# A change to a kernel

A Trainium2 kernel in Tile for eight cores. Each change is traced through the code before it is run; then its result is given, and at the end why.

## The inputs

From the reference program:

~~~python
D_MODEL = 1024
BATCH = 1
SEQ = 1024
DEPTH = 2
N_HEADS = 16
N_KV_HEADS = 4
HEAD_DIM = 64
GROUP = N_HEADS // N_KV_HEADS
ATTN_WIDTH = N_HEADS * HEAD_DIM
KV_WIDTH = N_KV_HEADS * HEAD_DIM
WINDOW = 128
BLOCK = 128
ATTN_IN = 2 * ATTN_WIDTH + 2 * KV_WIDTH
POOL_WIDTH = D_MODEL
POOL_WINDOWS = (2, 4, 8, 16)
N_POOL_GROUPS = len(POOL_WINDOWS)
POOL_GC = POOL_WIDTH // N_POOL_GROUPS
POOL_IN = 2 * POOL_WIDTH
N_MIXERS = 2
N_A = (DEPTH + 1) // 2
N_B = DEPTH // 2
EPS = 1e-6
DEPTH_2 = 1
GRID_W = 64
N_META = 16
NA_HEADS = 8
NA_HEAD_DIM = 64
NA_WIDTH = NA_HEADS * NA_HEAD_DIM
NA_WIN_H = 8
NA_WIN_W = 16
HG_HEADS = 4
HG_DK = 128
HG_DV = 128
HG_KDIM = HG_HEADS * HG_DK
HG_VDIM = HG_HEADS * HG_DV
HG_CHUNK = 16
D_FF = 4 * D_MODEL
IN_SPLIT = (NA_WIDTH, NA_WIDTH, NA_WIDTH,
            HG_KDIM, HG_KDIM, HG_KDIM, HG_VDIM, HG_VDIM,
            D_MODEL, D_MODEL)
IN_COLS = sum(IN_SPLIT)
_drawn_inputs = setup_float32
def setup_float32(seed=0):
    out = dict(first_inputs(seed))
    for name, value in second_inputs(seed + 1).items():
        if name != "x":
            out[name + "_2"] = value
    return out
def setup_float32(seed=0):
    import zlib
    import numpy as np
    out = dict(_drawn_inputs(seed))
    spreads = {}
    factors = {'attn_sinks': 8.0, 'hg_norm_2': 3.246, 'na_rpb_2': 8.0, 'hg_lb_logits_2': 3.477}
    for name, (base, spread) in spreads.items():
        noise = np.random.default_rng([zlib.crc32(name.encode()), seed]).standard_normal(out[name].shape)
        drawn = base * np.exp(spread * noise) if base else spread * noise
        out[name] = __import__('jax').numpy.asarray(drawn.astype(out[name].dtype))
    for name, factor in factors.items():
        out[name] = (out[name] * factor).astype(out[name].dtype)
    return out
def setup_inputs():
    return {k: jnp.asarray(v).astype(jnp.bfloat16) for k, v in setup_float32(0).items()}
~~~

## The kernel

This version passes the check below. Parts that the changes do not touch are left out, as marked.

~~~python
import ml_dtypes
import numpy as np
import concourse.bass as bass
import concourse.tile as tile
from concourse import mybir
from concourse.kernels.custom_comms.mesh import (
    tile_mesh_allgather_device,
    tile_mesh_alltoall_device,
)
from concourse.kernels.custom_comms.operand import get_peer_info
from concourse.libnrt import (
    TRN2_NUM_CORES_PER_NODE,
    PhysicalAddress,
    logical_to_physical_core_id,
)
BF = mybir.dt.bfloat16
F32 = mybir.dt.float32
U16 = mybir.dt.uint16
ACT = mybir.ActivationFunctionType
ALU = mybir.AluOpType
AX = mybir.AxisListType
G = [list(range(8))]
EPS = 1e-6
NEG = -1e30
NRING = 10
T2 = 17
T4 = 9
LEVELS = (1, 2, 4, 8, 16, 32, 64)
def input_shard_spec():
    return {}
# ... lines 31 to 75 left out
        same = (i // (2 * h)) == (j // (2 * h))
# ... lines 77 to 85 left out
def kernel(tc, ins, outs):
    nc = tc.nc
    v, s, pe, gp, sy = nc.vector, nc.scalar, nc.tensor, nc.gpsimd, nc.sync
    C = {k: nc.inline_tensor(a, name="cst_" + k) for k, a in _consts().items()}
    pid = nc.partition_id()
    lo, hi = slice(0, 64), slice(64, 128)
    import contextlib
    with contextlib.ExitStack() as ctx:
        P = lambda name, bufs: ctx.enter_context(tc.sbuf_pool(name=name, bufs=bufs))
# ... lines 95 to 99 left out
        psumt = ctx.enter_context(tc.psum_pool(name="psumt", bufs=2))
        dpool = ctx.enter_context(tc.tile_pool(name="dram", bufs=1, space=bass.MemoryType.DRAM))
        ctx.enter_context(nc.allow_non_contiguous_dma(reason="per-core columns and small tables"))
        ctx.enter_context(tc.manual_schedule())
        def mm_bank():
            return psum.tile([128, 512], F32, name="mm", tag="mm")
        def tr_bank():
            return psumt.tile([128, 1024], BF, name="tr", tag="tr")
        def t2(name, shape=(128, 8, 128), dt=BF):
            return ap.tile(list(shape), dt, name=name, tag="t2", bufs=T2)
        def t4(name, shape=(128, 1024), dt=F32):
            return ap.tile(list(shape), dt, name=name, tag="t4", bufs=T4)
        def wtile():
            return wp.tile([128, 8, 512], BF, name="w", tag="w")
        def kpn(src, p=128):
            return src.rearrange("(k p) n -> p k n", p=p)
        def wload(src, c0, n=512):
            t = wtile()
            sy.dma_start(out=t[:, :, :n], in_=kpn(src[:, c0 : c0 + n]))
            return t
        X = ins["x"][0]
# ... lines 121 to 123 left out
        mhalf = cp.tile([128, 4], F32, name="mhalf")
        gp.memset(mhalf[:], -0.5)
        warm = cp.tile([128, 4], F32, name="warm")
        s.activation(warm[:], mhalf[:], ACT.Tanh)
        ident = cp.tile([128, 128], BF, name="ident")
        s.dma_start(out=ident[:], in_=C["ident"][:])
        zt = ap.tile([23, 64], BF, name="zt")
        gp.memset(zt[:], 0.0)
        s.dma_start(out=zt[4:19, 17:48], in_=ins["na_rpb_2"][0, bass.ds(pid, 1)].rearrange("o a b -> (o a) b"))
        rows = cp.tile([44, 128], BF, name="rows")
        s.dma_start(out=rows[0:16], in_=ins["norm_g"][:].rearrange("i (k p) -> (i k) p", p=128))
        swa = cp.tile([128, 512], BF, name="swa")
# ... lines 136 to 139 left out
        parity = cp.tile([128, 2], F32, name="parity")
        s.dma_start(out=parity[:], in_=C["par"][bass.ds(pid, 1)].rearrange("o p n -> (o p) n"))
        CT = dpool.tile([3, 16, 23, 32], BF, name="CT")
        def row_load(i, vec):
            n = 4 if i == 5 else 8
            sy.dma_start(out=rows[8 * i : 8 * i + n], in_=vec.rearrange("(k p) -> k p", p=128))
        W1 = ins["attn_w_in"][0]
        W2 = ins["pool_w_in"][0]
        WI = ins["w_in_2"][0]
        w_q = [wload(W1, 0)]
        w_kv = wload(W1, 1024)
        sink = cp.tile([128, 16], BF, name="sink")
# ... lines 152 to 159 left out
        bands = cp.tile([128, 4, 128], BF, name="bands")
        sy.dma_start(out=bands[:], in_=C["bands"][bass.ds(pid, 1)].rearrange("o p g n -> (o p) g n"))
        halo = cp.tile([128, 4, 16], BF, name="halo")
# ... lines 163 to 166 left out
        lbl = ap.tile([128, 2], BF, name="lbl")
# ... lines 168 to 175 left out
        fg = cp.tile([128, 1024], BF, name="fg")
        sy.dma_start(out=fg[:], in_=ins["final_g"][:].partition_broadcast(128))
        w_o2 = [wload(ins["pool_w_out"][0], 0), wload(ins["pool_w_out"][0], 512)]
        nab = cp.tile([128, 6, 384], BF, name="nab")
        def bias_rows(hh):
            for rl in range(8):
                d0 = 4 + rl - 4 * hh
                gp.dma_start(
                    out=nab[rl * 16 : rl * 16 + 16, hh * 3 : hh * 3 + 3, :].rearrange("p c (a b) -> p c a b", a=12),
                    in_=CT[:, :, d0 : d0 + 12, :].rearrange("c p a b -> p c a b"),
                )
        gT = cp.tile([128, 44], F32, name="gT")
        gcol = {}
        def put_gcol(r0, r1, names):
            tb = tr_bank()
            pe.transpose(tb[:, 0:r1], rows[0:r1], ident[0:r1, 0:r1])
            v.tensor_copy(gT[:, r0:r1], tb[:, r0:r1])
            for i, name in enumerate(names):
                gcol[name] = gT[:, r0 + 8 * i : r0 + 8 * i + (4 if name == "hg" else 8)]
        def sq(parts, n=128, eng="s"):
            ss = sp.tile([128, 2], F32, name="ss", tag="ss", bufs=4)
            for i, a in enumerate(parts):
                junk = sp.tile([128, 1024], BF, name="junk", tag="junk", bufs=1)
                w = a.shape[-1]
                if eng == "s":
                    s.activation(junk[:n, 0:w], a, ACT.Square, scale=1.0 / 32, accum_out=ss[:n, i : i + 1])
                else:
                    v.scalar_tensor_tensor(junk[:n, 0:w], a, 1.0 / 1024, a, ALU.mult, ALU.mult, accum_out=ss[:n, i : i + 1])
            return ss
        def rstd(ss, n=128, parts=2):
            if parts == 1:
                v.tensor_scalar(ss[:n, 0:1], ss[:n, 0:1], EPS, None, ALU.add)
            else:
                v.tensor_scalar(ss[:n, 0:1], ss[:n, 0:1], ss[:n, 1:2], EPS, ALU.add, ALU.add)
            if parts == 3:
                v.tensor_tensor(ss[:n, 0:1], ss[:n, 0:1], ss[:n, 2:3], ALU.add)
            r = sp.tile([128, 1], F32, name="r", tag="r", bufs=4)
            gp.tensor_tensor(r[:n], ss[:n, 0:1], mhalf[:n, 0:1], ALU.pow)
            return r
        halves = [slice(0, 512), slice(512, 1024)]
        def to_T(src, r, gname, out3, n=128, split=True):
            h = scaled(src, r, n, split)
            transposed(h, gname, out3, n)
        def scaled(src, r, n=128, split=True):
            h = sp.tile([128, 1024], BF, name="h", tag="h", bufs=2)
            v.tensor_scalar(h[:n, halves[0]], src[:, halves[0]], r[:n], None, ALU.mult)
            if split:
                s.activation(h[:n, halves[1]], src[:, halves[1]], ACT.Copy, scale=r[:n])
            else:
                v.tensor_scalar(h[:n, halves[1]], src[:, halves[1]], r[:n], None, ALU.mult)
            return h
        def transposed(h, gname, out3, n=128):
            tbs = [tr_bank(), tr_bank()]
            for k in range(8):
                pe.transpose(tbs[k // 4][:, (k % 4) * n : (k % 4) * n + n], h[:n, k * 128 : (k + 1) * 128], ident[:n, :n])
            for i in range(2 if n < 128 else 1):
                v.tensor_tensor(
                    out3[:, 4 * i : 4 * i + 4], tbs[i][:, 0 : 4 * n].rearrange("p (k n) -> p k n", k=4),
                    gcol[gname][:, 4 * i : 4 * i + 4, None].to_broadcast([128, 4, n]), ALU.mult,
                )
            if n == 128:
                for k in range(4):
                    s.activation(out3[:, 4 + k], tbs[1][:, k * n : k * n + n], ACT.Copy, scale=gcol[gname][:, 4 + k : 5 + k])
        def silu2(dst, src, n=512):
            th = sp.tile([128, 512], F32, name="th", tag="th", bufs=2)
            s.activation(th[:, :n], src, ACT.Tanh, scale=0.5)
            v.scalar_tensor_tensor(dst, th[:, :n], 1.0, src, ALU.add, ALU.mult)
        hT = t4("hT", (128, 8, 256), BF)
        def square(src, dst):
            junk = sp.tile([128, 1024], BF, name="junk", tag="junk", bufs=1)
            s.activation(junk[:, 0 : src.shape[-1]], src, ACT.Square, scale=1.0 / 32, accum_out=dst)
        def sq2(x):
            ss = sp.tile([128, 2], F32, name="ss", tag="ss", bufs=4)
            square(x[:, halves[0]], ss[:, 0:1])
            junk2 = sp.tile([128, 512], F32, name="junk2", tag="th", bufs=2)
            v.scalar_tensor_tensor(junk2[:], x[:, halves[1]], 1.0 / 1024, x[:, halves[1]], ALU.mult, ALU.mult, accum_out=ss[:, 1:2])
            return ss
# ... lines 253 to 266 left out
        qT, szT, yT = t2("qT"), t2("szT"), t2("yT")
        flat = lambda t: t.rearrange("p j n -> p (j n)")
        def proj_T(w, hx):
            b = mm_bank()
            for j in range(4):
                for k in range(8):
                    pe.matmul(b[:, j * 128 : j * 128 + 128], w[:, k, j * 128 : j * 128 + 128], hx[:, k, :], start=k == 0, stop=k == 7)
            return b
        hO = hT[:, :, 128:256]
        def q_evac(c, b):
            s.activation(flat(qT[:, 4 * c : 4 * c + 4, :]), b[:], ACT.Copy, scale=0.125)
        nsink = cp.tile([128, 16], F32, name="nsink")
        v.tensor_scalar(nsink[:], sink[:], -1.0, None, ALU.mult)
        st = {}
        def att_m(u):
            c, two = divmod(u, 2)
            ll = slice(64 * two, 64 * two + 64)
            nm = sp.tile([128, 4], F32, name="nm", tag="nm")
            hs = nsink[:].rearrange("p (c j t) -> p c t j", c=2, t=2)[:, c, two]
            banks = []
            for jp in range(2):
# ... lines 288 to 298 left out
            es = sp.tile([128, 4], F32, name="es", tag="es")
            v.tensor_tensor(es[:], nm[:], hs, ALU.subtract)
            st[u] = banks, nm, es
        def att_e(u):
            banks, nm, es = st[u]
            pr = sp.tile([128, 4, 256], BF, name="pr", tag="pr", bufs=2)
            den = sp.tile([128, 4], F32, name="den", tag="den")
            for i in range(4):
                s.activation(pr[:, i], banks[i // 2][:, (i % 2) * 256 : (i % 2) * 256 + 256], ACT.Exp, bias=nm[:, i : i + 1], accum_out=den[:, i : i + 1])
            s.activation(es[:], es[:], ACT.Exp)
            st[u] = pr, den, es
        def att_n(u):
            pr, den, es = st[u]
            v.tensor_tensor(den[:], den[:], es[:], ALU.add)
            rd = sp.tile([128, 4], F32, name="rd", tag="rd")
            v.reciprocal(rd[:], den[:])
            for j in range(4):
                v.tensor_scalar(pr[:, j], pr[:, j], rd[:, j : j + 1], None, ALU.mult)
        def att_t(u):
            pr = st[u][0]
            tb = tr_bank()
            for j in range(4):
                for b in range(2):
                    pe.transpose(tb[:, (2 * j + b) * 128 : (2 * j + b) * 128 + 128], pr[:, j, b * 128 : b * 128 + 128], ident[:])
            pts = sp.tile([128, 1024], BF, name="pts", tag="pts", bufs=2)
            v.tensor_copy(pts[:], tb[:])
            st[u] = pts
        def att_o(u):
            c, two = divmod(u, 2)
            pts = st[u]
            if two == 0:
                st["ob"] = mm_bank()
            ob = st["ob"]
            for j in range(4):
                kv = (4 * c + j) // 2
                for b in range(2):
                    o = (2 * j + b) * 128
                    pe.matmul(
                        ob[64 * two : 64 * two + 64, j * 128 : j * 128 + 128], vt[:, b, kv * 64 : kv * 64 + 64], pts[:, o : o + 128],
                        start=b == 0, stop=b == 1, skip_group_check=True,
                    )
        def att_y(c):
            v.scalar_tensor_tensor(flat(yT[:, 4 * c : 4 * c + 4, :]), st["ob"][:], 0.5, flat(szT[:, 4 * c : 4 * c + 4, :]), ALU.mult, ALU.mult)
        qb = proj_T(w_q[0], hO)
        kTs = [ap.tile([128, 2, 256], BF, name=f"kT{i}", tag="t2", bufs=T2) for i in range(2)]
        for c in range(2):
            kb = mm_bank()
            for k in range(8):
                pe.matmul(kb[:, 0:256], w_kv[:, k, c * 128 : c * 128 + 128], hT[:, k, :], start=k == 0, stop=k == 7)
            cpy = (s.copy, v.tensor_copy)[c]
            for par, src in enumerate((lo, hi)):
                cpy(kTs[c][lo, par], kb[src, 0:256])
                cpy(kTs[c][hi, par], kb[src, 0:256])
        q_evac(0, qb)
        att_m(0)
# ... lines 354 to 384 left out
        PC = [(0, slice(0, 512)), (1, slice(512, 768)), (1, slice(768, 1024))]
        def cols_mm(xT, w, ks, banks, i):
            n, cs = PC[i]
            o = slice(cs.start - 512 * n, cs.stop - 512 * n)
            for k in ks:
                pe.matmul(banks[i][:, o], xT[:, k, :], w[n][:, k, o], start=k == 0, stop=k == 7)
            return i, cs, banks[i][:, o]
        def first_half(xT, w):
            banks = [mm_bank() for _ in PC]
            for i in range(3):
                cols_mm(xT, w, range(4), banks, i)
            return banks
        def second_half(xT, w, banks):
            for i in range(3):
                yield cols_mm(xT, w, range(4, 8), banks, i)
# ... lines 400 to 407 left out
        ss_x1 = sp.tile([128, 4], F32, name="ss_x1", tag="ss1")
# ... lines 409 to 414 left out
        lb = ap.tile([128, 4], F32, name="lb")
# ... lines 416 to 424 left out
        for n in range(2):
            b = mm_bank()
            for k in range(8):
                pe.matmul(b[:], h1T[:, k, :], w_u[n][:, k, :], start=k == 0, stop=k == 7)
            (s.copy, v.tensor_copy)[n](u[:, halves[n]], b[:])
        amT = ap.tile([128, 8, 16], BF, name="amT")
        uh = t2("uh", (128, 1024))
# ... lines 432 to 435 left out
        def after(d, trigger):
            tc.add_manual_dep(
                d.ins, trigger.ins.name,
                mybir.DependencyInfo(mybir.DependencyClass.Sync, mybir.DependencyReason.DATA),
                reason="the gather goes first",
            )
        wtp = ap.tile([128, 8, 768], BF, name="wtp", tag="t12", bufs=1)
        for dst, src, n in (
            (128, 2048, 64), (192, 2560, 64),
            (256, 1536, 64), (320, 1024, 64),
            (0, 0, 64), (64, 512, 64),
        ):
            d = sy.dma_start(out=wtp[:, :, dst : dst + n], in_=kpn(WI[:, bass.ds(pid * 64 + src, n)]))
            after(d, halo_trig)
        sy.dma_start(out=wtp[:, :, 384:512], in_=kpn(WI[:, bass.ds((pid // 2) * 128 + 3072, 128)]))
# ... lines 451 to 456 left out
        jrev = cp.tile([128, 128], BF, name="jrev")
        sy.dma_start(out=jrev[:], in_=C["jrev"][:])
        lvl = cp.tile([128, 11, 32], U16, name="lvl")
        sy.dma_start(out=lvl[:], in_=C["lvl"][:])
        nfg = cp.tile([128, 1024], BF, name="nfg")
# ... lines 462 to 465 left out
        for c in range(2):
            spz = t2("spz", (128, 4, 128))
            zb = proj_T(w_pz[c], h1T)
            if c == 0:
# ... lines 470 to 472 left out
                for ct in range(8):
                    pe.matmul(pb4[ct // 4][:, ct % 4, :], u[:, ct * 128 : ct * 128 + 128], bands[:, ct // 2, :], start=True, stop=True)
                s.copy(pT[:, 0:4, 16:], pb4[0][:, :, 16:])
                v.tensor_copy(pT[:, 4:8, 16:], pb4[1][:, :, 16:])
                hh16 = sp.tile([128, 8, 16], F32, name="hh16", tag="hh16", bufs=1)
# ... lines 478 to 496 left out
        ss1 = sp.tile([128, 4], F32, name="ss1", tag="ss1")
        ss2 = sp.tile([128, 4], F32, name="ss2", tag="ss2")
# ... lines 499 to 509 left out
        ra = sp.tile([128, 1], F32, name="ra", tag="ra")
        gp.tensor_tensor(ra[:], ss2[:, 0:1], mhalf[:, 0:1], ALU.pow)
        rx = sp.tile([128, 1], F32, name="rx", tag="rx")
        gp.tensor_tensor(rx[:], ss1[:, 0:1], mhalf[:, 0:1], ALU.pow)
        aT = t2("aT")
        to_T(y2[:], ra, "nx", aT[:])
# ... lines 516 to 528 left out
        NT = 1040
        u_ = t4("u_", (128, NT))
        nak = t2("nak", (64, NT))
        ivm = ap.tile([16, 128], BF, name="ivm")
        nvm2 = ap.tile([128, 128], BF, name="nvm2")
        gp.memset(nvm2[:], 0.0)
        prs = [ap.tile([128, 512], BF, name=f"prn{i}") for i in range(3)]
        for i in range(3):
            gp.memset(prs[i][:, 400:512], 0.0)
        b = mm_bank()
        for t in range(2):
            for k in range(8):
                pe.matmul(b[:, t * 16 : t * 16 + 16], wtp[:, k, t * 128 : t * 128 + 128], amT[:, k, :], start=k == 0, stop=k == 7)
        v.tensor_copy(nak[:, 0:16], b[hi, 0:16])
        s.activation(u_[:, 0:16], b[:, 16:32], ACT.Tanh, scale=0.5)
        b = mm_bank()
        for k in range(8):
            pe.matmul(b[0:16, 0:192], amT[:, k, :], wtp[:, k, 320:512], start=k == 0, stop=k == 7)
        for t in range(2):
            v.tensor_scalar(nvm2[0:16, 64 * t : 64 * t + 64], b[0:16, 0:64], parity[0:16, t : t + 1], None, ALU.mult)
        v.tensor_copy(ivm[:], b[0:16, 64:192])
        v.tensor_tensor(nab[:], nab[:], namv, ALU.add)
        first = []
        def wload2(out, src):
            h = out.shape[1] // 2
            d = sy.dma_start(out=out[:, 0:h], in_=src[:, 0:h])
            sy.dma_start(out=out[:, h:], in_=src[:, h:])
            if not first:
                after(d, trig)
                first.append(d)
        def full(src, c0):
            t = wtile()
            wload2(t[:], kpn(src[:, c0 : c0 + 512]))
            return t
        rows4 = lambda t: t[:].rearrange("p a b -> p (a b)").rearrange("p (k n) -> p k n", k=4)
        w_hg = wtile()
        wload2(rows4(w_hg), kpn(ins["w_hg_out_2"][0]))
# ... lines 566 to 576 left out
        def tp(m0, half):
            b = mm_bank()
            for k in range(8):
                pe.matmul(b[:], wtp[:, k, m0 : m0 + 128], aTp[k // 2][:, 4 * half : 4 * half + 4, k % 2, :], start=k == 0, stop=k == 7)
            return b
# ... lines 582 to 585 left out
        lb_, c_, lbc, nc_ = (lb[:, i : i + 1] for i in range(4))
        gp.memset(Sx[hi, 0:16], 0.0)
        gp.memset(Px[lo, 0:16], 0.0)
        bq = [mm_bank(), mm_bank()]
        for kp in range(4):
# ... lines 591 to 594 left out
        for half in range(2):
            th = sp.tile([128, 512], F32, name="th", tag="th", bufs=2)
            s.activation(th[lo], bq[half][lo, :], ACT.Tanh, scale=0.5)
            ths.append(th)
        tots = {1: F}
        def tot_of(h):
            n0 = 0 if h <= 8 else 16
            tot = tots[h]
            tv = tot[:, n0 // h :].rearrange("p (b two) -> p b two", two=2) if h > 1 else tot[:].rearrange("p (b two) -> p b two", two=2)
            return tv
        def next_tot(h):
            tv = tot_of(h)
            nb = tv.shape[1]
            nt = ap.tile([128, nb], F32, name=f"tot{h}")
            v.tensor_tensor(nt[:, :, None], tv[:, :, 0:1], tv[:, :, 1:2], ALU.mult)
            tots[2 * h] = nt
        def nv_windows(half):
            b3 = bq[half][hi, :].rearrange("p (a r c) -> p a r c", r=4, c=64)
            for g in range(4):
                s.copy(nvw[half][hi, :, g], b3[:, :, :, W0[g] : W0[g] + 32])
        for half in range(2):
            cs = halves[half]
            v.scalar_tensor_tensor(qq[lo, cs], ths[half][lo], 1.0, bq[half][lo, :], ALU.add, ALU.mult)
            gp.tensor_copy(qq[hi, cs], qq[lo, cs])
        nv_windows(0)
        for half in range(2):
            cs = halves[half]
            c0 = 16 + 512 * half
            zs = slice(0 if half == 0 else c0, c0 + 512)
            ps = slice(c0, c0 + 512)
            bz = tp(128, half)
            s.activation(u_[:, ps], bz[:], ACT.Tanh, scale=0.5)
            v.tensor_scalar(F[:, zs], u_[:, zs], lb[:, 1:2], lb[:, 2:3], ALU.mult, ALU.add)
            gp.tensor_tensor(Px[lo, ps], qq[lo, cs], F[lo, ps], ALU.mult)
            s.activation(Px[hi, zs], u_[hi, zs], ACT.Identity, scale=lb[hi, 3:4], bias=lb[hi, 1:2])
            v.tensor_tensor(Sx[hi, ps], qq[hi, cs], F[hi, ps], ALU.mult)
            v.tensor_scalar(Sx[lo, zs], u_[lo, zs], lb[lo, 3:4], lb[lo, 1:2], ALU.mult, ALU.add)
            if half == 0:
                nv_windows(1)
        next_tot(1)
        q3 = qq[:].rearrange("p (c t) -> p c t", c=8)
        k3 = kk[:].rearrange("p (c t) -> p c t", c=8)
        def kk_copy():
            s.activation(kk[:], u_[:, 16:], ACT.Identity, scale=lb[:, 3:4], bias=lb[:, 1:2])
        def qk(half):
            lev["qk", half] = tp(0, half)
        def qk_out(half):
            cs = halves[half]
            b = lev["qk", half]
            s.activation(
                naq[:, cs].rearrange("p (g r c) -> p r g c", g=4, r=8),
                b[lo, :].rearrange("p (r g c) -> p r g c", g=4, r=8), ACT.Copy, scale=0.125,
            )
            s.copy(nak[:, 16 + 512 * half : 528 + 512 * half], b[hi, :])
        def ivs(half, js=range(4)):
            if 0 in js:
                lev["iv", half] = mm_bank()
            b = lev["iv", half]
            for j in js:
                for k in range(8):
                    pe.matmul(b[:, j * 128 : j * 128 + 128], aTp[k // 2][:, 4 * half + j, k % 2, :], wtp[:, k, 384:512], start=k == 0, stop=k == 7)
        def iv_out(half):
            s.copy(flat(iv[:, 4 * half : 4 * half + 4, :]), lev["iv", half][:])
        At, KsT, Qin = t2("At"), t2("KsT"), t2("Qin")
        Ac = ap.tile([128, 8, 32], BF, name="Ac", tag="t1", bufs=1)
        kmT = ap.tile([64, 16], BF, name="kmT")
        lev = {}
        def level(h, fwd=None, bwd=None):
            n0 = 0 if h <= 8 else 16
            nb = (NT - n0) // (2 * h)
            fl = lambda t: t[:, n0:].rearrange("p (b two h) -> p b two h", two=2, h=h)
            T = t2(f"T{h}", (128, NT))
            if h < 64:
                v.tensor_copy(fl(T)[:, :, 0], fl(Sx)[:, :, 0])
                s.copy(fl(T)[:, :, 1], fl(Px)[:, :, 1])
            tv = tot_of(h)
            e1, e0 = (tv[:, :, t : t + 1].to_broadcast([128, nb, h]) for t in (1, 0))
            if h < 64:
                gp.tensor_tensor(fl(Px)[:, :, 1], fl(Px)[:, :, 1], e0, ALU.mult)
                if fwd:
                    level_out(fwd, (0,))
                v.tensor_tensor(fl(Sx)[:, :, 0], fl(Sx)[:, :, 0], e1, ALU.mult)
            else:
                f3 = lambda t: t.rearrange("p c (two h) -> p c two h", two=2)
                Ko, Qo = f3(KsT[:]), f3(Qin[:])
                gp.tensor_tensor(Qo[lo, :, 1], fl(Px)[lo, :, 1], e0[lo], ALU.mult)
                s.copy(Ko[lo, :, 1], fl(Sx)[lo, :, 1])
                s.copy(Ko[hi, :, 0], fl(Px)[hi, :, 0])
                v.tensor_tensor(Ko[lo, :, 0], fl(Sx)[lo, :, 0], e1[lo], ALU.mult)
                v.tensor_tensor(Ko[hi, :, 1], fl(Px)[hi, :, 1], e0[hi], ALU.mult)
                v.tensor_copy(fl(T)[:, :, 0], fl(Sx)[:, :, 0])
                s.copy(fl(T)[:, :, 1], fl(Px)[:, :, 1])
            if 1 < h < 64:
                next_tot(h)
            if fwd:
                level_out(fwd, (1,))
            if h == 16:
                gp.tensor_copy(kmT[:], Sx[lo, 0:16])
            lev[h] = T
        def q_in():
            fl = lambda t: t[:, 16:].rearrange("p (b two h) -> p b two h", two=2, h=64)
            e1 = tot_of(64)[:, :, 1:2].to_broadcast([128, 8, 64])
            Qo = Qin[:].rearrange("p c (two h) -> p c two h", two=2)
            gp.tensor_tensor(Qo[hi, :, 0], fl(Sx)[hi, :, 0], e1[hi], ALU.mult)
            s.copy(Qo[hi, :, 1], fl(Sx)[hi, :, 1])
            s.copy(Qo[lo, :, 0], fl(Px)[lo, :, 0])
        def level_mm(h):
            T3 = lev[h][:, 16:].rearrange("p (c t) -> p c t", c=8)
            bf, bb = mm_bank(), mm_bank()
            w = max(h, 32)
            for c in range(8):
                o = slice(c * w, c * w + w)
                for blk in range(128 // (2 * h) if h >= 32 else 4):
                    if h >= 32:
                        r0, r1 = 2 * h * blk, 2 * h * blk + h
                        pe.matmul(bf[r0 : r0 + h, o], T3[lo, c, r0 : r0 + h], T3[lo, c, r1 : r1 + h], start=True, stop=True)
                        pe.matmul(bb[r1 : r1 + h, o], T3[hi, c, r1 : r1 + h], T3[hi, c, r0 : r0 + h], start=True, stop=True)
                    else:
                        r0 = 32 * blk
                        pe.matmul(bf[r0 : r0 + 32, o], T3[lo, c, r0 : r0 + 32], T3[lo, c, r0 : r0 + 32], start=True, stop=True)
                        pe.matmul(bb[r0 : r0 + 32, o], T3[hi, c, r0 : r0 + 32], T3[hi, c, r0 : r0 + 32], start=True, stop=True)
            lev[h] = (bf, bb, w)
        def level_out(h, ts=(0, 1)):
            w = lev[h][2]
            for t in ts:
                bk = lev[h][t]
                b3 = bk[:, 0 : 8 * w].rearrange("p (c n) -> p c n", c=8)
                if h >= 32:
                    for blk in range(64 // h):
                        r = (2 * h * blk, 2 * h * blk + h)
                        (s.copy if t == 0 else v.tensor_copy)(At[r[t] : r[t] + h, :, r[1 - t] : r[1 - t] + h], b3[r[t] : r[t] + h])
                elif h == 1 and t == 0:
                    v.tensor_copy(Ac[:], b3)
                else:
                    n = 2 * (16, 8, 4, 2, 1).index(h) + t
                    v.copy_predicated(Ac[:], lvl[:, n : n + 1, :].to_broadcast([128, 8, 32]), b3)
        def diag_mm():
            b = mm_bank()
            for c in range(8):
                for blk in range(4):
                    r0 = 32 * blk
                    pe.matmul(b[r0 : r0 + 32, c * 32 : c * 32 + 32], k3[:, c, r0 : r0 + 32], q3[:, c, r0 : r0 + 32], start=True, stop=True)
            lev["d"] = b
        def diag_out():
            v.copy_predicated(Ac[:], lvl[:, 10:11, :].to_broadcast([128, 8, 32]), lev["d"][:, 0:256].rearrange("p (c n) -> p c n", c=8))
        def merge():
            for blk in range(4):
                r = slice(32 * blk, 32 * blk + 32)
                (v.tensor_copy, s.copy)[blk % 2](At[r, :, 32 * blk : 32 * blk + 32], Ac[r])
        vw = [t2(f"vw{i}", (128, 2, 4, 128)) for i in range(2)]
        ona = t2("ona", (128, 8, 128))
        k3n = nak[:, 16:].rearrange("p (r c) -> p r c", c=64)
        ona4 = ona[:].rearrange("p s (r c) -> p (s r) c", c=64)
        na = {}
        def na_v():
            lev["vw"] = tr_bank()
            for rb in range(4):
                for g in range(4):
                    o = (rb * 4 + g) * 64
                    pe.transpose(lev["vw"][:, o : o + 64], nvw[rb // 2][hi, rb % 2, g].rearrange("p r c -> p (r c)"), ident[hi, 64:128])
        def vw_out(i):
            src = lev["vw"][:, 512 * i : 512 * i + 512].rearrange("p (a b c) -> p a b c", a=2, b=4)
            for t in range(2):
                s.activation(vw[i][:, :, :, 64 * t : 64 * t + 64], src, ACT.Copy, scale=parity[:, t : t + 1])
        def na_s(i):
            hh, g = divmod(i, 4)
            cv = (0, 1, 1, 2)[g]
            b = mm_bank()
            lq = naq[:, i * 128 : i * 128 + 128]
            pe.matmul(b[:, 0:384], jrev[:], nab[:, hh * 3 + 2 - cv, :], start=True, stop=False, skip_group_check=True)
            pe.matmul(b[:, 0:384], lq, k3n[:, 4 * hh : 4 * hh + 12, W0[g] : W0[g] + 32], start=False, stop=True, skip_group_check=True)
            pe.matmul(b[:, 384:400], lq, nak[:, 0:16], start=True, stop=True, skip_group_check=True)
            na[i] = b
        def na_m(i):
            nm = sp.tile([128, 1], F32, name="nm1", tag="nm1")
            v.tensor_reduce(nm[:], na[i][:, 0:400], AX.X, ALU.max, negate=True)
            na[i] = na[i], nm
        def na_e(i):
            b, nm = na[i]
            pr = prs[i % 3]
            den = sp.tile([128, 1], F32, name="den1", tag="den1")
            s.activation(pr[:, 0:400], b[:, 0:400], ACT.Exp, bias=nm[:], accum_out=den[:])
            na[i] = pr, den
        def na_n(i, eng=None):
            pr, den = na[i]
            rd = sp.tile([128, 1], F32, name="rd1", tag="rd1")
            v.reciprocal(rd[:], den[:])
            (eng or v).tensor_scalar(pr[:, 0:400], pr[:, 0:400], rd[:], None, ALU.mult)
        def na_t(i):
            pr = na[i][0]
            tb = tr_bank()
            for j in range(4):
                pe.transpose(tb[:, j * 128 : j * 128 + 128], pr[:, j * 128 : j * 128 + 128], ident[:])
            na[i] = tb
        def na_c(i, cpy=None):
            tb = na[i]
            pt = sp.tile([128, 512], BF, name="ptn", tag="ptn", bufs=3)
            (cpy or s.copy)(pt[:], tb[:, 0:512])
            na[i] = pt, tb
        def na_o(i):
            hh, g = divmod(i, 4)
            pt, tb = na[i]
            ob = tb[:, 512:768].bitcast(F32)
            for j in range(3):
                pe.matmul(ob, vw[(hh + j) // 2][:, (hh + j) % 2, g, :], pt[:, j * 128 : j * 128 + 128], start=j == 0, stop=False, skip_group_check=True)
            pe.matmul(ob, nvm2[:], pt[:, 384:512], start=False, stop=True, skip_group_check=True)
            na[i] = ob
        def na_w(i, cpy=None):
            hh, g = divmod(i, 4)
            ob = na[i]
            (cpy or v.tensor_copy)(
                ona4[:, 8 * hh : 8 * hh + 8, 16 * g : 16 * g + 16], ob.rearrange("p (r c) -> p r c", r=8)
            )
        tgl = [t2(f"tgl{i}") for i in range(2)]
        def gate(gi, half):
            for p in range(2):
                gate_part(gi, half, p)
        def gate_part(gi, half, p):
            if p == 0:
                lev["g", gi, half] = mm_bank()
            b, m0 = lev["g", gi, half], 512 + 128 * gi
            for k in range(4 * p, 4 * p + 4):
                pe.matmul(b[:], wtp[:, k, m0 : m0 + 128], aTp[k // 2][:, 4 * half : 4 * half + 4, k % 2, :], start=k == 0, stop=k == 7)
        def gate_out(gi, half):
            b = lev["g", gi, half]
            s.activation(tgl[gi][:, 4 * half : 4 * half + 4, :], b[:].rearrange("p (r t) -> p r t", r=4), ACT.Tanh, scale=0.5)
        Kst, Sb, oh = t2("Kst"), t2("Sb"), t2("oh")
        Dc = ap.tile([128, 8], F32, name="Dc")
        km = ap.tile([16, 64], BF, name="km")
        St = t4("St", (128, 8, 128))
        def state_dc():
            tot = tots[128] = ap.tile([128, 8], F32, name="tot128")
            t64 = tot_of(64)
            gp.tensor_tensor(tot[:, :, None], t64[:, :, 0:1], t64[:, :, 1:2], ALU.mult)
            gp.tensor_copy(Dc[lo], tot[lo])
            for j in range(8):
                gp.tensor_copy(Dc[hi, j : j + 1], tot[hi, 7 - j : 8 - j])
            gp.memset(St[hi, 0, :], 0.0)
            gp.memset(Sb[hi, 7, :], 0.0)
        def km_t():
            lev["km"] = tr_bank()
            pe.transpose(lev["km"][0:16, 0:64], kmT[:], ident[lo, 0:64])
        def km_out():
            s.copy(km[:], lev["km"][0:16, 0:64])
        def s0_mm():
            lev["s0"] = lev["km"][:, 512:768].bitcast(F32)
            pe.matmul(lev["s0"][lo], km[:], ivm[:], start=True, stop=True)
        def s0_out():
            s.copy(St[lo, 0, :], lev["s0"][lo])
        def state_t():
            tbs = [tr_bank(), tr_bank()]
            for i, c in enumerate((0, 7, 1, 6, 2, 5, 3, 4)):
                pe.transpose(tbs[i // 4][:, (i % 4) * 128 : (i % 4) * 128 + 128], KsT[:, c, :], ident[:])
            v.tensor_copy(flat(Kst[:, 0:4]), tbs[0][:, 0:512])
            s.copy(flat(Kst[:, 4:8]), tbs[1][:, 0:512])
        def state_u():
            U = [mm_bank(), mm_bank()]
            slot = {0: 0, 7: 1, 1: 2, 6: 3, 2: 4, 5: 5, 3: 6, 4: 7}
            for j in range(7):
                for half, c in ((lo, j), (hi, 7 - j)):
                    pe.matmul(U[j // 4][half, (j % 4) * 128 : (j % 4) * 128 + 128], Kst[:, slot[c], half], iv[:, c, :], start=True, stop=True)
            lev["U"] = U
        def scan(j):
            v.scalar_tensor_tensor(St[:, j + 1, :], St[:, j, :], Dc[:, j : j + 1], lev["U"][j // 4][:, (j % 4) * 128 : (j % 4) * 128 + 128], ALU.mult, ALU.add)
            s.copy(Sb[hi, 6 - j], St[hi, j + 1])
            if j in (2, 4, 6):
                a = {2: 0, 4: 4, 6: 6}[j]
                v.tensor_copy(Sb[lo, a : j + 2], St[lo, a : j + 2])
        def state_out():
            bA, bB = mm_bank(), mm_bank()
            for i, c in enumerate((3, 4, 2, 5, 1, 6, 0, 7)):
                b = (bA, bB)[i // 4]
                o = slice((c - 2) * 128, (c - 1) * 128) if i < 4 else slice((c % 4) * 128 if c < 2 else (c - 4) * 128, ((c % 4) + 1) * 128 if c < 2 else (c - 3) * 128)
                pe.matmul(b[:, o], At[:, c, :], iv[:, c, :], start=True, stop=False)
                pe.matmul(b[:, o], Qin[:, c, :], Sb[:, c, :], start=False, stop=True)
            s.activation(flat(oh[:, 2:6, :]), bA[:], ACT.Copy, scale=0.5)
            v.tensor_scalar(flat(oh[:, 0:2, :]), bB[:, 0:256], 0.5, None, ALU.mult)
            v.tensor_scalar(flat(oh[:, 6:8, :]), bB[:, 256:512], 0.5, None, ALU.mult)
        tg = [t2(f"tg{i}") for i in range(2)]
        onr = t2("onr")
        onp = t2("onp", (128, 4, 128))
        ohr = t2("ohr")
        a2a = lambda o, i_: tile_mesh_alltoall_device(tc, o, i_, "R P S F -> S P R F", replica_groups=G)
        ohr4 = ohr[:].rearrange("p (h two) n -> p h two n", two=2)
        onr4 = onr[:].rearrange("p (h two) n -> p h two n", two=2)
        o4 = t2("o4", (128, 4, 128), F32)
        ssq = sp.tile([128, 4], F32, name="ssq", tag="ssq")
        rq = sp.tile([128, 4], F32, name="rq", tag="rq")
        og, ogT = t2("og", (128, 512)), t2("ogT", (128, 4, 128))
        tbs = t4("tbs", (128, 8, 128))
        w_hgv = rows4(w_hg)
        def hg_sum():
            v.tensor_tensor(o4[:], ohr4[:, :, 0], ohr4[:, :, 1], ALU.add)
            for i in range(4):
                junk = sp.tile([128, 1024], BF, name="junk", tag="junk", bufs=1)
                if i < 2:
                    s.activation(junk[:, 0:128], o4[:, i], ACT.Square, scale=128**-0.5, accum_out=ssq[:, i : i + 1])
                else:
                    v.scalar_tensor_tensor(og[:, i * 128 : i * 128 + 128], o4[:, i], 1.0 / 128, o4[:, i], ALU.mult, ALU.mult, accum_out=ssq[:, i : i + 1])
        def hg_rstd():
            v.tensor_scalar(ssq[:], ssq[:], EPS, None, ALU.add)
            gp.tensor_tensor(rq[:], ssq[:], mhalf[:], ALU.pow)
            for i in range(4):
                if i < 2:
                    v.tensor_scalar(og[:, i * 128 : i * 128 + 128], o4[:, i], rq[:, i : i + 1], None, ALU.mult)
                else:
                    s.activation(og[:, i * 128 : i * 128 + 128], o4[:, i], ACT.Copy, scale=rq[:, i : i + 1])
        def hg_norm():
            tb = tr_bank()
            for i in range(4):
                pe.transpose(tb[:, i * 128 : i * 128 + 128], og[:, i * 128 : i * 128 + 128], ident[:])
            v.tensor_tensor(flat(ogT[:]), tb[:, 0:512], flat(sgh[:]), ALU.mult)
        def hg_proj(n):
            bh = mm_bank()
            for j in range(4):
                o = slice(j * 128, j * 128 + 128)
                for k in range(4):
                    pe.matmul(bh[:, o], w_hgv[:, k, 512 * n + j * 128 : 512 * n + j * 128 + 128], ogT[:, k, :], start=k == 0, stop=k == 3)
            v.scalar_tensor_tensor(tbs[:, 4 * n : 4 * n + 4], tg[1][:, 4 * n : 4 * n + 4, :], 1.0, bh[:].rearrange("p (j t) -> p j t", j=4), ALU.add, ALU.mult)
        vc = v.tensor_copy
        qk(0)
        qk(1)
        level(1)
        qk_out(0)
        level_mm(1)
        ivs(0)
        level(2)
        qk_out(1)
        level_mm(2)
        ivs(1)
        level(4, fwd=1)
        iv_out(0)
        level_mm(4)
        gate(1, 0)
        level(8, fwd=2)
        iv_out(1)
        kk_copy()
        level_mm(8)
        gate_part(1, 1, 0)
        level(16, fwd=4)
        gate_out(1, 0)
        na_v()
        gate_part(1, 1, 1)
        level_mm(16)
        level(32, fwd=8)
        level_mm(32)
        km_t()
        level(64)
        km_out()
        s0_mm()
        s0_out()
        state_dc()
        q_in()
        level_out(16)
        state_t()
        gate_out(1, 1)
        level_out(32)
        gate_part(0, 0, 0)
        level_mm(64)
        state_u()
        scan(0)
        scan(1)
        scan(2)
        gate_part(0, 0, 1)
        level_out(64)
        gate_out(0, 0)
        scan(3)
        diag_mm()
        scan(4)
        gate_part(0, 1, 0)
        scan(5)
        scan(6)
        diag_out()
        merge()
        vw_out(0)
        na_s(0)
        gate_part(0, 1, 1)
        na_s(1)
        na_m(0)
        state_out()
        a2a(ohr[:], oh[:])
        na_e(0)
        vw_out(1)
        na_m(1)
        na_e(1)
        na_n(0)
        gate_out(0, 1)
        na_t(0)
        na_s(2)
        a2a(tg[1][:], tgl[1][:])
        a2a(tg[0][:], tgl[0][:])
        for i in range(8):
            if i + 3 < 8:
                na_s(i + 3)
            if i + 2 < 8:
                na_m(i + 2)
                na_e(i + 2)
            if i + 1 < 8:
                na_n(i + 1)
                na_t(i + 1)
            na_c(i)
            if i:
                na_w(i - 1)
            if i == 5:
                hg_sum()
            if i == 6:
                hg_rstd()
            na_o(i)
        hg_norm()
        na_w(7)
        a2a(onr[:], ona[:])
        hg_proj(0)
        hg_proj(1)
        v.tensor_tensor(onp[:], onr4[:, :, 0], onr4[:, :, 1], ALU.add)
        mixT = t2("mixT")
        x4 = t4("x4")
        x4_banks = [mm_bank() for _ in PC]
        for n in range(2):
            bn = mm_bank()
            for j in range(4):
                o = slice(j * 128, j * 128 + 128)
                for k in range(4):
                    pe.matmul(bn[:, o], w_nav[:, k, 512 * n + j * 128 : 512 * n + j * 128 + 128], onp[:, k, :], start=k == 0, stop=k == 3)
            tas = sp.tile([128, 4, 128], F32, name="tas", tag="th", bufs=2)
            v.scalar_tensor_tensor(tas[:], tg[0][:, 4 * n : 4 * n + 4, :], 1.0, bn[:].rearrange("p (j t) -> p j t", j=4), ALU.add, ALU.mult)
            v.tensor_tensor(mixT[:, 4 * n : 4 * n + 4], tas[:], tbs[:, 4 * n : 4 * n + 4], ALU.add)
        for i in range(3):
            cols_mm(mixT, w_ow, range(4), x4_banks, i)
        ss4 = sp.tile([128, 4], F32, name="ss4", tag="ss1")
        for i, cs, b in second_half(mixT, w_ow, x4_banks):
            v.scalar_tensor_tensor(x4[:, cs], b, 0.5, x3[:, cs], ALU.mult, ALU.add)
            square(x4[:, cs], ss4[:, i : i + 1])
        mT = t2("mT")
        to_T(x4[:], rstd(ss4, parts=3), "nm", mT[:])
        fall = [t4(f"fall{i}", (128, 8, 256), BF) for i in range(4)]
        for a in fall:
            gp.memset(a[:], 0.0)
        hid = ap.tile([128, 32, 128], BF, name="hid", tag="t12", bufs=1)
        for n in range(8):
            b = proj_T(w_up[n], mT)
            rl = sp.tile([128, 512], F32, name="rl", tag="th", bufs=2)
            s.activation(rl[:], b[:], ACT.Relu)
            v.tensor_tensor(flat(hid[:, 4 * n : 4 * n + 4, :]), rl[:], b[:], ALU.mult)
        x5, y5 = t4("x5"), t4("y5")
        ss5 = sp.tile([128, 4], F32, name="ss5", tag="ss1")
        x5_banks = [mm_bank() for _ in PC]
        def down(i, ks):
            n, cs = PC[i]
            o = slice(cs.start - 512 * n, cs.stop - 512 * n)
            for k in ks:
                pe.matmul(x5_banks[i][:, o], hid[:, k, :], rows4(w_dn[k // 4])[:, k % 4, cs], start=k == 0, stop=k == 31)
            return cs, x5_banks[i][:, o]
        for k in range(24):
            for i in range(3):
                down(i, [k])
        for i in range(3):
            cs, bk = down(i, range(24, 32))
            v.tensor_tensor(x5[:, cs], bk, x4[:, cs], ALU.add)
            square(x5[:, cs], ss5[:, i : i + 1])
            v.tensor_tensor(y5[:, cs], x5[:, cs], nfg[:, cs], ALU.mult)
        r = rstd(ss5, parts=3)
        fins = [t2(f"fin{i}", (128, 256)) for i in range(4)]
        for i in range(4):
            cs = slice(256 * i, 256 * i + 256)
            if i % 2 == 0:
                v.tensor_scalar(fins[i][:], y5[:, cs], r[:], None, ALU.mult)
            else:
                s.activation(fins[i][:], y5[:, cs], ACT.Copy, scale=r[:])
        with tc.collective(replica_groups=G, shared_outs=[a[:] for a in fall], sems=4) as cc:
            for arm in tc.SwitchCoreId([mybir.EngineType.Pool], n=4 * TRN2_NUM_CORES_PER_NODE):
                rank = arm.logical % 8
                dst = PhysicalAddress.from_phys(
                    logical_to_physical_core_id(arm.logical - rank, arm.node_id_4, trn_type="TRN2")
                )
                peer = get_peer_info(arm.pa, dst)
                for i in range(4):
                    cc.remote_dma(
# ... lines 1072 to 1080 left out
~~~

## The check

Each version is built for the chip and then run in the instruction-level simulator with its race detector on. The run must end, and the outputs must be finite and agree with the reference within bounds. A version can fail by a data race, a semaphore race, a deadlock, NaN or inf, wrong values, a read of memory that it has not written, or a refusal by the build. The simulator fills memory that was never written with NaN and refuses most reads of bytes that still belong to an earlier tile. Tile gives a tile its slot at its first write; tiles of one tag take their slots in the order in which the code first writes them, while other ready work may be reordered; a deadlock over slots is found when the kernel is built.

## Change 1, to the kernel above

~~~diff
--- before.py
+++ after.py
@@ -691,11 +691,14 @@
             if h == 16:
                 gp.tensor_copy(kmT[:], Sx[lo, 0:16])
             lev[h] = T
-        def q_in():
+        def q_in_pool():
             fl = lambda t: t[:, 16:].rearrange("p (b two h) -> p b two h", two=2, h=64)
             e1 = tot_of(64)[:, :, 1:2].to_broadcast([128, 8, 64])
             Qo = Qin[:].rearrange("p c (two h) -> p c two h", two=2)
             gp.tensor_tensor(Qo[hi, :, 0], fl(Sx)[hi, :, 0], e1[hi], ALU.mult)
+        def q_in():
+            fl = lambda t: t[:, 16:].rearrange("p (b two h) -> p b two h", two=2, h=64)
+            Qo = Qin[:].rearrange("p c (two h) -> p c two h", two=2)
             s.copy(Qo[hi, :, 1], fl(Sx)[hi, :, 1])
             s.copy(Qo[lo, :, 0], fl(Px)[lo, :, 0])
         def level_mm(h):
@@ -742,6 +745,7 @@
                 r = slice(32 * blk, 32 * blk + 32)
                 (v.tensor_copy, s.copy)[blk % 2](At[r, :, 32 * blk : 32 * blk + 32], Ac[r])
         vw = [t2(f"vw{i}", (128, 2, 4, 128)) for i in range(2)]
+        vwt = t2("vwt", (128, 1024))
         ona = t2("ona", (128, 8, 128))
         k3n = nak[:, 16:].rearrange("p (r c) -> p r c", c=64)
         ona4 = ona[:].rearrange("p s (r c) -> p (s r) c", c=64)
@@ -752,10 +756,13 @@
                 for g in range(4):
                     o = (rb * 4 + g) * 64
                     pe.transpose(lev["vw"][:, o : o + 64], nvw[rb // 2][hi, rb % 2, g].rearrange("p r c -> p (r c)"), ident[hi, 64:128])
-        def vw_out(i):
-            src = lev["vw"][:, 512 * i : 512 * i + 512].rearrange("p (a b c) -> p a b c", a=2, b=4)
-            for t in range(2):
-                s.activation(vw[i][:, :, :, 64 * t : 64 * t + 64], src, ACT.Copy, scale=parity[:, t : t + 1])
+        def vw_out():
+            s.copy(vwt[:], lev["vw"][:])
+        def vw_place():
+            v4 = vwt[:].rearrange("p (a b c) -> p a b c", a=4, b=4)
+            for i in range(2):
+                for t in range(2):
+                    gp.tensor_scalar(vw[i][:, :, :, 64 * t : 64 * t + 64], v4[:, 2 * i : 2 * i + 2], parity[:, t : t + 1], None, ALU.mult)
         def na_s(i):
             hh, g = divmod(i, 4)
             cv = (0, 1, 1, 2)[g]
@@ -925,62 +932,63 @@
         level(4, fwd=1)
         iv_out(0)
         level_mm(4)
+        na_v()
         gate(1, 0)
         level(8, fwd=2)
         iv_out(1)
-        kk_copy()
+        vw_out()
         level_mm(8)
         gate_part(1, 1, 0)
         level(16, fwd=4)
         gate_out(1, 0)
-        na_v()
+        level_mm(16)
+        km_t()
+        km_out()
+        level(32, fwd=8)
         gate_part(1, 1, 1)
-        level_mm(16)
-        level(32, fwd=8)
         level_mm(32)
-        km_t()
+        s0_mm()
         level(64)
-        km_out()
-        s0_mm()
         s0_out()
         state_dc()
-        q_in()
+        q_in_pool()
+        vw_place()
         level_out(16)
         state_t()
+        level_mm(64)
         gate_out(1, 1)
         level_out(32)
+        kk_copy()
+        state_u()
         gate_part(0, 0, 0)
-        level_mm(64)
-        state_u()
         scan(0)
         scan(1)
         scan(2)
         gate_part(0, 0, 1)
         level_out(64)
-        gate_out(0, 0)
         scan(3)
         diag_mm()
+        gate_out(0, 0)
         scan(4)
-        gate_part(0, 1, 0)
         scan(5)
         scan(6)
         diag_out()
+        q_in()
         merge()
-        vw_out(0)
         na_s(0)
-        gate_part(0, 1, 1)
+        gate_part(0, 1, 0)
         na_s(1)
         na_m(0)
+        na_e(0)
         state_out()
         a2a(ohr[:], oh[:])
-        na_e(0)
-        vw_out(1)
         na_m(1)
+        na_n(0)
         na_e(1)
-        na_n(0)
-        gate_out(0, 1)
+        gate_part(0, 1, 1)
         na_t(0)
         na_s(2)
+        gate_out(0, 1)
         a2a(tg[1][:], tgl[1][:])
         a2a(tg[0][:], tgl[0][:])
         for i in range(8):
~~~

### Trace

1. Hunks in order.
 - `q_in` splits: `q_in_pool` keeps the Pool product into `Qin[hi, :, first half]`; `q_in` keeps the two ScalarE copies.
 - New tile `vwt`, (128,1024) BF, tag t2.
 - `vw_out(i)` becomes one `s.copy` of the whole tr bank to `vwt`, and `vw_place` does four `gp.tensor_scalar` into `vw[0]`, `vw[1]`.
 - In the call list, `na_v`, `vw_out`, `km_t`, `km_out` and `s0_mm` move earlier. `kk_copy`, `q_in`, `gate_out(0,0)`, `gate_part(0,1,*)` and `gate_out(0,1)` move later. `level_mm(64)` and `state_u` shift around the gates, and `na_e(0)`, `na_n(0)` move up.
 - Tags touched: mm, tr, t2, t4.

2. Is all of `Qin` written before `state_out` reads `Qin[:, c, :]`? `level(64)` writes `Qo[lo, :, 1]`, `q_in_pool` writes `Qo[hi, :, 0]`, and `q_in` writes `Qo[hi, :, 1]` and `Qo[lo, :, 0]`. The four quarters cover partitions 0-127 and both 64-column halves. `q_in()` stands before `merge()`, ahead of `state_out()`. Does anything alter `Sx` or `Px` between? The last in-place scaling is at h=32, and `level(64)` writes only `Ko`, `Qo` and T64. The late copies see the same values.

3. Does `vwt` hold the right bytes? `na_v` makes 16 transposes, o = (4rb+g)·64: trip 0 writes 0:64, trip 7 writes 448:512, trip 15 writes 960:1024. All 1024 columns (2048 bytes, one bank) are written before `s.copy(vwt[:], lev["vw"][:])`. ScalarE may read bf16 from PSUM.
 The new view has a=4, b=4, c=64. For i=1, `v4[:, 2:4]` starts at column 512, as the old `512 * i` did. Each output slice is (128,2,4,64), matching its input; t=0 and t=1 fill columns 0:64 and 64:128 of `vw[i]`. `na_o` reads all 128 columns, much later.

4. Is `gp.tensor_scalar` legal here? `vwt`, `vw` and `parity` are SBUF tiles. The Trainium skill's PSUM page bars GpSimd from PSUM, and the PSUM read stays on ScalarE. The scalar is [128,1] F32. Output dtype and values match the old ACT Copy with scale.

5. Does the early `na_v` have its source? `nvw` is filled by `nv_windows(0)` and `nv_windows(1)`, both before `qk(0)`. Nothing printed in between rewrites it.

6. tr tag, two banks. `na_v` takes one, freed by `vw_out` before `km_t`. `km_t` takes one; `s0_mm` writes columns 512:768 of it, and `s0_out` reads it. `state_t` needs two, and its second bank waits for `s0_out`, which is ahead of it in the code. Is `kmT` ready for the moved `km_t`? `gp.tensor_copy(kmT[:], Sx[lo, 0:16])` is in `level(16)`, which is before. `km_out` precedes `s0_mm`, so `km` is written before its read. The rotation has no cycle.

7. mm tag: the pool line is left out; eight PSUM banks less two leave at most six. Live count, following the code:
 - qk 2; qk_out(0) leaves 1; level_mm(1) and ivs(0) 4; qk_out(1) 3; level_mm(2) and ivs(1) 6.
 - fwd=1 and iv_out(0) leave 3; level_mm(4) and gate 1,0 make 6.
 - fwd=2 and iv_out(1) leave 3; level_mm(8) and gate 1,1 make 6.
 - fwd=4 and gate_out(1,0) leave 3; level_mm(16) 5; fwd=8 leaves 3; level_mm(32) 5.
 - level_out(16) 3; level_mm(64) 5; gate_out(1,1) and level_out(32) 2; state_u 4; gate 0,0 5.
 - level_out(64) 3; diag 4; gate_out(0,0) 3; scan(6) and diag_out 0.
 - na_s(0), gate 0,1, na_s(1) 3; na_e(0) 2; state_out 4, evacuated to 2.
 The count never passes six. The moved `level_mm(64)` before `gate_out(1,1)` reaches only 5.

8. t2 tag, 17 slots. Could `vwt`, or the longer lives of `Sx` and `Px`, starve a first write? Some declarations are left out; taking `Sx`, `Px`, `qq`, `kk`, `naq`, `nvw`, `iv` and `sgh` all as t2 is the pessimistic case. At `vw_place`: nak, qq, Sx, Px, sgh, naq, iv, vwt, tgl1, KsT, Qin, T64, Sb are 13, and vw0 and vw1 make 15. `Kst` makes 16 if Pool has not yet finished with `vwt`. Then KsT, T64 and vwt go, and At and kk give 15. `state_u` frees Kst, `diag_mm` frees qq and kk, `q_in` frees Sx and Px, all before `oh`. The most is 16 of 17. Even a wait at `Kst` would be for Pool's `vw_place`, which depends on nothing later.

9. t4 tag, nine slots. `u_` now lives until `kk_copy`, which follows `s0_out` and the memset of `St` on their queues. Does `St` still get a slot without `u_`'s? If it could not, ScalarE would wait at `s0_out` for a release queued behind it. `F` is last used by `next_tot(1)` and `level(1)`. If it has tag t4, as its size suggests, every tile live with `u_` and `F` already fitted in nine, so `F`'s slot serves `St`. No other t4 tile is first written between in the printed lines. `F`'s declaration is left out, so this closes on a likely reading.

10. `kk`: its first reader is `diag_mm`, after `kk_copy`; `u_` is not rewritten meanwhile. The late copy is sound.

11. Gates: `gate_part(0,1,0)` opens the bank with k=0..3, `gate_part(0,1,1)` ends with k=7, then `gate_out(0,1)` reads. na_s and state_out use other banks, so their `start` cannot clear its bits. Both halves of `tgl[0]` and `tgl[1]` are written before their a2a. `gate_out(1,1)` follows `gate_part(1,1,1)`.

12. Softmax: `na_m(0)`, `na_e(0)`, `na_n(0)`, `na_t(0)` keep their order, as do `na_m(1)`, `na_e(1)`; the loop starts `na_n(1)`. `prs[0]` is next written by `na_e(3)` at i=1, after `na_t(0)`. Cross-engine waits come from Tile's dependency tracking.

13. Weighing: no unwritten read, illegal operand or bank overflow was found. The riskiest new access is `St`'s first write while `u_` is still held, closed by `F` ending in `level(1)`; next is Pool's read of `vwt`, closed by the full-bank `s.copy`. A slot deadlock through an omitted declaration is the remaining risk. The forecast is a pass.

Verdict before the run: it passes the check (chance of passing: 80 in 100).

### Result

The version passed the check.

## Why change 1 passed

A near version deadlocked:

~~~text
concourse.bass_interp.DeadlockException: Deadlock detected!
Tile tr_1821 (needed by I-1823, InstMatmult from kernel.py::850) is waiting for a slot of tag 'tr' (without tag= or offset=, a tile's tag is its name) of pool 'psumt' (bufs=2); all of that tag's slots are held by tr_1730, tr_1794.
Tile w_1120 (needed by I-1121, InstDMACopy from kernel.py::554) is waiting for a slot of tag 'w' (without tag= or offset=, a tile's tag is its name) of pool 'weights' (bufs=10); all of that tag's slots are held by w_1090, w_1093, w_1096, w_1099, w_1102, w_1105, w_1108, w_1111, w_1114, w_1117.
[cut]
~~~

From that version to this one:

~~~diff
--- before.py
+++ after.py
@@ -746,4 +746,5 @@
                 (v.tensor_copy, s.copy)[blk % 2](At[r, :, 32 * blk : 32 * blk + 32], Ac[r])
         vw = [t2(f"vw{i}", (128, 2, 4, 128)) for i in range(2)]
+        vwt = t2("vwt", (128, 1024))
         ona = t2("ona", (128, 8, 128))
         k3n = nak[:, 16:].rearrange("p (r c) -> p r c", c=64)
@@ -756,8 +757,11 @@
                     o = (rb * 4 + g) * 64
                     pe.transpose(lev["vw"][:, o : o + 64], nvw[rb // 2][hi, rb % 2, g].rearrange("p r c -> p (r c)"), ident[hi, 64:128])
-        def vw_out(i):
-            src = lev["vw"][:, 512 * i : 512 * i + 512].rearrange("p (a b c) -> p a b c", a=2, b=4)
-            for t in range(2):
-                s.activation(vw[i][:, :, :, 64 * t : 64 * t + 64], src, ACT.Copy, scale=parity[:, t : t + 1])
+        def vw_out():
+            s.copy(vwt[:], lev["vw"][:])
+        def vw_place():
+            v4 = vwt[:].rearrange("p (a b c) -> p a b c", a=4, b=4)
+            for i in range(2):
+                for t in range(2):
+                    gp.tensor_scalar(vw[i][:, :, :, 64 * t : 64 * t + 64], v4[:, 2 * i : 2 * i + 2], parity[:, t : t + 1], None, ALU.mult)
         def na_s(i):
             hh, g = divmod(i, 4)
@@ -929,8 +933,9 @@
         iv_out(0)
         level_mm(4)
+        na_v()
         gate(1, 0)
         level(8, fwd=2)
         iv_out(1)
-        kk_copy()
+        vw_out()
         level_mm(8)
         gate_part(1, 1, 0)
@@ -938,13 +943,15 @@
         gate_out(1, 0)
         level_mm(16)
-        na_v()
+        km_t()
+        km_out()
         level(32, fwd=8)
         gate_part(1, 1, 1)
         level_mm(32)
-        km_t()
+        s0_mm()
         level(64)
-        km_out()
+        s0_out()
         state_dc()
         q_in_pool()
+        vw_place()
         level_out(16)
         state_t()
@@ -952,6 +959,5 @@
         gate_out(1, 1)
         level_out(32)
-        s0_mm()
-        s0_out()
+        kk_copy()
         state_u()
         gate_part(0, 0, 0)
@@ -969,5 +975,4 @@
         diag_out()
         q_in()
-        vw_out(0)
         merge()
         na_s(0)
@@ -981,5 +986,4 @@
         na_n(0)
         na_e(1)
-        vw_out(1)
         gate_part(0, 1, 1)
         na_t(0)
~~~

The easiest place to break was the two-slot `tr` tag around `state_t()`.

In the near version `na_v()` fills one bank, which stays live until `vw_out(1)`, called after `na_e(1)`. `km_t()` fills the other, which stays live until `s0_out()`, because `s0_mm` writes columns 512:768 of that same tile. There, `s0_mm()` and `s0_out()` stand after `state_t()` and `level_out(32)`. The first transpose of `state_t` therefore waits for a bank whose release lies behind it in the code, and `s0_out` cannot run early, because it needs `s0_mm`, a TensorE instruction that the code places behind that transpose. The message agrees: `tr_1821` has no slot, and both are held by `tr_1730` and `tr_1794`. These are likely the `na_v` and `km_t` tiles. The number pair 1821 and I-1823 fits `tbs = [tr_bank(), tr_bank()]`. The `w` lines are likely a consequence.

This version removes both holds. `s.copy(vwt[:], lev["vw"][:])` empties the first bank before `km_t()`, and `s0_mm()` and `s0_out()` stand before `state_t()`. The kernel before the change kept its late `vw_out(1)` but had `s0_out()` before `state_t()`; the one free bank could serve `tbs[0]` and then `tbs[1]`.

The rule comes from the check's text and the message: a tile gets its slot at its first write, in code order, from `bufs=2`.

On a chip. No chip run of this version is shown, and a pass in the simulator leaves that open.

The trace in hindsight. The forecast was right. Step 6 decided it: `vw_out` frees the first bank, and `s0_out` "is ahead of it in the code". Step 13 nevertheless ranked `St` and `vwt` as riskiest.

Step 7 has a false count: "diag 4; gate_out(0,0) 3". `scan(3)` is the last reader of `U[0]`, since `j // 4` is 0 for j from 0 to 3. After `level_out(64)` leaves 3, `scan(3)` leaves 2, `diag_mm` makes 3 and `gate_out(0,0)` leaves 2. The peak of six stands.

Step 9 puts `kk_copy` behind the memset of `St` on its queue. `kk_copy` is a ScalarE activation and the memset is `gp.memset`, so on one queue it follows only `s0_out`, which is all that the step's argument needed.

Steps 7, 8 and 9 rested on left-out pool or tile declarations. The pass settles that the `mm`, `t2` and `t4` slots suffice, not the guessed tags.

To carry over. When calls that fill and drain PSUM tiles of one tag are reordered, list for each later first write which earlier tiles hold the slots, and check that enough of their last readers stand before it in the code or can run while it waits (as the VectorE copy of `tbs[0]` could in the kernel before the change), counting later reuse of a tile's spare columns.
